# A change to a kernel

A Trainium2 kernel in raw Bass. Each change is traced through the code before it is run; then its result is given, and at the end why.

## The inputs

From the reference program:

~~~python
D_MODEL = 1024
BATCH = 1
SEQ = 256
DEPTH = 2
RMS_EPS = 1e-6
GLA_HEADS = 4
GLA_KEY_DIM = 64
GLA_VALUE_DIM = 128
GLA_GATE_RANK = 16
GLA_GATE_NORMALIZER = 16.0
GLA_CHUNK = 64
LRU_WIDTH = 512
LRU_BLOCKS = 8
LRU_CONV_WIDTH = 4
LRU_C = 8.0
DIL_PATTERNS = ((128, 1), (512, 4), (2048, 16))
N_PATTERNS = 3
DIL_HEADS = 4
DIL_HEAD_DIM = 128
ATTN_BLOCK = 128
ROPE_THETA = 500000.0
ROPE_DIMS = DIL_HEAD_DIM // 4
N_BRANCHES = 3
BRANCH_WIDTH = 512
N_EXPERTS = 16
N_GROUPS = 4
EXPERTS_PER_GROUP = N_EXPERTS // N_GROUPS
TOPK_GROUPS = 1
TOP_K = 2
EXPERT_FF = 512
MOE_BLOCK = 256
IN_SPLITS = (GLA_HEADS * GLA_KEY_DIM, GLA_HEADS * GLA_KEY_DIM, GLA_HEADS * GLA_VALUE_DIM,
             GLA_HEADS * GLA_VALUE_DIM, GLA_GATE_RANK, LRU_WIDTH, LRU_WIDTH,
             3 * N_PATTERNS * DIL_HEADS * DIL_HEAD_DIM, N_BRANCHES * D_MODEL)
IN_COLS = sum(IN_SPLITS)
kernel_name = 'hybrid_gla_rglru_dilated_moe'
~~~

The reference program's inputs, by name, type and shape:

~~~text
x: float32 [1, 256, 1024]
positions: int32 [1, 256]
norm1_gain: float32 [2, 1024]
w_in: float32 [2, 1024, 10256]
gla_gate_up: float32 [2, 16, 256]
gla_gate_bias: float32 [2, 256]
gla_out_gain: float32 [2, 128]
lru_conv_w: float32 [2, 4, 512]
lru_conv_b: float32 [2, 512]
lru_w_a: float32 [2, 8, 64, 64]
lru_b_a: float32 [2, 512]
lru_w_x: float32 [2, 8, 64, 64]
lru_b_x: float32 [2, 512]
lru_lambda: float32 [2, 512]
q_norm_gain: float32 [2, 128]
k_norm_gain: float32 [2, 128]
w_branch: float32 [2, 3, 512, 1024]
w_out: float32 [2, 1024, 1024]
norm2_gain: float32 [2, 1024]
router_w: float32 [1024, 16]
router_b: float32 [16]
w_gate: float32 [2, 16, 1024, 512]
w_up: float32 [2, 16, 1024, 512]
w_down: float32 [2, 16, 512, 1024]
~~~

## The kernel

This version passes the check below. Parts that the changes do not touch are left out, as marked.

~~~python
from contextlib import ExitStack
import numpy as np
import concourse.bass as bass
from concourse import mybir
F32 = mybir.dt.float32
F32R = mybir.dt.float32r
I32 = mybir.dt.int32
ALU = mybir.AluOpType
ACT = mybir.ActivationFunctionType
AX = mybir.AxisListType
P = 128
D = 1024
T = 256
NT = T // P
DC = D // P
DEPTH = 2
# ... lines 17 to 20 left out
WC = W // P
# ... lines 22 to 27 left out
NE, NG, FF = 16, 4, 512
FC = FF // P
CAP = 64
PAIRS = NE // 2
NPASS = T // CAP
UNIT = 4096
BLK = 1024
RING = 9
MIX_RING = 3
BASE = 1
# ... lines 38 to 51 left out
                  ("in", C_G + 2048), ("in", C_G + 2560), ("branch", 2),
                  ("out", 0), ("out", 1)])
MIX_USES = [len(MIXER_UNITS[s::MIX_RING]) for s in range(MIX_RING)]
# ... lines 55 to 61 stand in the diff
             ("g", 1, 0), ("p", 1, 0), ("g", 1, 1), ("p", 1, 1),
             ("g", 2, 0), ("g", 2, 1), ("p", 2, 0), ("p", 2, 1))
# ... lines 64 to 67 left out
PIECES = 4
PIECE = UNIT // PIECES
PLAN = [(J_VA + k, k, n) for k in range(J_G - J_VA) for n in range(PIECES)]
# ... lines 71 to 79 left out
    return max(i for i, (j, _, _) in enumerate(PLAN) if j == job)
def unit_pieces(unit):
    return max(i for i, (_, k, _) in enumerate(PLAN) if k == unit) + 1
# ... lines 83 to 85 left out
    out, at = {}, 0
    for name, width in widths:
# ... lines 88 to 100 left out
def build(nc, x, positions, const, par, gain1, gain2, w_mix, w_gate, w_up, w_down, out):
    with ExitStack() as ctx:
        def sb(name, shape, dt=F32):
            return ctx.enter_context(nc.sbuf_tensor(name, shape, dt))
        class Signal:
            def __init__(self, name, per, base=0):
                self.sem = ctx.enter_context(nc.semaphore(name))
                self.per = per
                self.base = base
            def at(self, l, k):
                return l * self.per + k + self.base
        def sem(name):
            return ctx.enter_context(nc.semaphore(name))
        ring = sb("ring", [P, MIX_RING, UNIT])
        with nc.sbuf_tensor("w_hi", [P, PIECES, PIECE], F32R) as w_hi, \
                nc.sbuf_tensor("w_lo", [P, PIECES, PIECE], F32R) as w_lo:
            pass
        ring_down = sb("ring_down", [P, 2, UNIT])
        with nc.sbuf_tensor("br_hi", [P, 2, BLK], F32R) as br_hi, nc.sbuf_tensor("br_lo", [P, 2, BLK], F32R) as br_lo:
            pass
        ring_up = sb("ring_up", [P, UNIT])
        with nc.sbuf_tensor("below_selT", [P, 4 * BLK + 512], F32), nc.sbuf_tensor("selT", [P, 2, T], F32R) as selT, \
                nc.sbuf_tensor("below_ys", [P, BLK], F32), nc.sbuf_tensor("ys_hi", [P, D], F32R) as ys_hi, \
                nc.sbuf_tensor("ys_lo", [P, D], F32R) as ys_lo, nc.sbuf_tensor("below_sel", [P, 6 * BLK], F32), \
                nc.sbuf_tensor("sel", [P, NT, 4 * CAP], F32R) as sel:
            pass
        arena = sb("arena", [P, 16 * BLK])
        with nc.sbuf_tensor("hn_hi", [P, NT, D], F32R) as hn_hi:
# ... lines 129 to 131 left out
        with nc.sbuf_tensor("hT_hi", [P, DC, T], F32R) as hT_hi, nc.sbuf_tensor("hT_lo", [P, DC, T], F32R) as hT_lo:
            pass
        ring_odd = sb("ring_odd", [P, UNIT])
        xs = sb("xs", [P, NT, D])
# ... lines 136 to 145 left out
        small = sb("small", [P, 96])
# ... lines 147 to 149 left out
        slotp = [ctx.enter_context(nc.psum_tensor(f"slot{i}", [P, 1024], F32)) for i in range(2)]
        M0 = ctx.enter_context(nc.psum_tensor("M0", [P, 1024], F32))
        M1 = ctx.enter_context(nc.psum_tensor("M1", [P, 1024], F32))
# ... lines 153 to 158 left out
        def blk(i, n=1, off=0, width=None):
            a = i * BLK + off
            return arena[:, a:a + (width or n * BLK)]
# ... lines 162 to 164 left out
        eps, one = c("eps"), c("one")
# ... lines 166 to 196 left out
        hTs = blk(4, width=FC * P)
        rank2 = blk(5, off=736, width=NE * NT).rearrange("p (e t) -> p e t", e=NE)
        gw2 = blk(5, off=768, width=NE * NT).rearrange("p (e t) -> p e t", e=NE)
        gslot = blk(5, off=800, width=2)
        def rt(i, n=NT * NE):
            return blk(5, off=32 * i, width=n)
        ss, sd, rinv = small[:, 0:2], small[:, 2:4], small[:, 4:6]
        etot = small[:, 6:14]
        asum, arinv = small[:, 14:22], small[:, 30:38]
        grinv = small[:, 85:93]
# ... lines 207 to 212 stand in the diff
        cmp4 = small[0:1, 70:74]
        mxc = small[0:1, 74:75]
        loaded = [sem(f"loaded{s}") for s in range(RING)]
        mix_loaded = [sem(f"mix_loaded{s}") for s in range(MIX_RING)]
        consts_in, more_consts_in, pos_in, x_out = sem("consts_in"), sem("more_consts_in"), sem("pos_in"), sem("x_out")
        x_in = [sem(f"x_in{t}") for t in range(NT)]
        quarter = [sem(f"quarter{n}") for n in range(PIECES)]
        gain1_in = sem("gain1_in")
        par_in, gain2_in = sem("par_in"), sem("gain2_in")
# ... lines 222 to 228 stand in the diff
        mg_hi_ready, mg_lo_ready = Signal("mg_hi_ready", 2), Signal("mg_lo_ready", 2)
        hT_hi_ready = Signal("hT_hi_ready", 2 * NT)
# ... lines 231 to 236 stand in the diff
        rw_ready, parts_ps, parts_sb = Signal("rw_ready", 1), Signal("parts_ps", NT), Signal("parts_sb", NT)
        zero_one_ready, group_known = sem("zero_one_ready"), Signal("group_known", 1)
        low_ps, low_sb, z_ps = Signal("low_ps", 1), Signal("low_sb", 1), Signal("z_ps", 1)
        z_abs, decay_exp, decay_ln = Signal("z_abs", 1), Signal("decay_exp", 1), Signal("decay_ln", 1)
        cum_ready, exps_ready, gqk_ready = Signal("cum_ready", 1), Signal("exps_ready", 1), Signal("gqk_ready", 1)
# ... lines 242 to 257 left out
        logit_ps, rt_max, rt_exp = Signal("logit_ps", 1), Signal("rt_max", 1), Signal("rt_exp", 1)
        member_ready, rank_ps, count_ps = (Signal(n, 1) for n in ("member_ready", "rank_ps", "count_ps"))
        chosen_sum = Signal("chosen_sum", 1)
        hn_hi_ready, hn_lo_ready = Signal("hn_hi_ready", NT), Signal("hn_lo_ready", NT + 1)
        sel_ready, sel_hot, xg_ps, xg_sb = sem("sel_ready"), sem("sel_hot"), sem("xg_ps"), sem("xg_sb")
# ... lines 263 to 276 stand in the diff
            return 6 * it + 4 + USED_BASE
        def pair_done(it):
            return 6 * it + 6 + USED_BASE
# ... lines 280 to 290 left out
        def source(i):
            _, k, n = PLAN[i]
            if MIXER_UNITS[k][0] == "branch":
                view = ring[:, k % MIX_RING, :].rearrange("p (c n) -> p c n", c=WC)
                half, n = n // 2, n % 2
                return view[:, 2 * n:2 * n + 2, half * 512:(half + 1) * 512]
            view = in_layout(i, ring[:, k % MIX_RING, :])
            if len(view.shape) == 2:
                return view[:, n * PIECE:(n + 1) * PIECE]
            width = view.shape[2] // PIECES
            return view[:, :, n * width:(n + 1) * width]
        def piece_of(parts, i):
            return in_layout(i, parts[:, i % PIECES, :])
        @block.sync
        def _(sp):
            x_tiles = x.rearrange("b (t p) d -> p (b t) d", p=P)
            sp.dma_start(cst[:, 0:NFIRST], const[:, 0:NFIRST]).then_inc(consts_in, 16)
            for t in range(NT):
                sp.dma_start(xs[:, t, :], x_tiles[:, t, :]).then_inc(x_in[t], 16)
# ... lines 310 to 323 left out
            sp.dma_start(cst[:, NFIRST:], const[:, NFIRST:]).then_inc(more_consts_in, 16)
            mixer_unit(0, 2)
# ... lines 326 to 332 stand in the diff
                def couple(slot, pair, stage, half):
                    src = (w_gate, w_up, w_down)[stage][l:l + 1, bass.ds(pair, 1), half:half + 1]
# ... lines 335 to 368 left out
                for q in range(RING, COUPLES):
                    sp.wait_ge(half_used, 6 * start + q - RING + 1 + USED_BASE)
# ... lines 371 to 376 left out
                end = sp.value_load(pairs_end[0:1, 0:1], min_val=PAIRS * (l + 1), max_val=DEPTH * NPASS * PAIRS)
                with sp.If(end > start + PAIRS):
                    with sp.Fori(start + PAIRS, end, 2) as it:
                        for c in range(12):
                            sp.wait_ge(half_used, 6 * it + max(c - RING + 1, 0) + USED_BASE)
                            settle(sp)
                            couple(c % RING, it // 2 % (PAIRS // 2) * 2 + c // 6, c % 6 // 2, c % 2)
                start = end
                if l + 1 < DEPTH:
                    for k, slot in ((0, RING0), (2, RING2), (1, RING1)):
                        sp.wait_ge(half_used, 6 * end - 12 + (slot + 1 if slot >= 3 else slot + RING + 1) + USED_BASE)
                        settle(sp)
# ... lines 389 to 399 stand in the diff
        @block.tensor
        def _(pe):
# ... lines 402 to 407 stand in the diff
            pe.wait_ge(consts_in, 16)
            def keep_busy(n):
                for _ in range(n):
                    mm(M0[:, 768:768 + P], ident, ident, start=True, stop=True)
            start = 0
            for l in range(DEPTH):
                def taken_wait(j):
                    pe.wait_ge(taken[j % 2].sem, taken[j % 2].at(l, j // 2 + 1))
# ... lines 416 to 424 stand in the diff
                        last.then_inc((norm1_half, job_done)[half].sem, 1)
                def first_values():
                    o = slotp[J_VA % 2]
                    for half in range(2):
                        for t in range(NT):
# ... lines 430 to 440 stand in the diff
                                                  w[:, n, cc * 512:(cc + 1) * 512], start=n == cc == k == 0,
                                                  stop=n == PIECES - 1 and cc == 1 and k == 2)
# ... lines 443 to 451 left out
                def router_parts(t):
                    for half in range(2):
# ... lines 454 to 457 left out
                        for cc in range(4 * half, 4 * half + 4):
                            g = cc % 4 * LOW
                            last = mm(M0[g:g + LOW, t * 512:t * 512 + P], rwg[:, cc, :], hT[:, cc, t * P:(t + 1) * P],
                                      start=half == 0, stop=half == 1, skip_group_check=True)
                    last.then_inc(parts_ps.sem, 1)
                def stay_busy(n):
# ... lines 464 to 470 stand in the diff
                    ends = i == last_piece(PLAN[i][0])
                    last.then_inc(job_done.sem if ends else piece_used.sem, 1)
                def channel_major(j, h_hi, h_lo, middle=None):
                    pieces = [i for i in range(len(PLAN)) if PLAN[i][0] == j]
# ... lines 475 to 477 left out
                    for n, i in enumerate(pieces):
                        parts = parts_of(i, h_hi, h_lo)
# ... lines 480 to 487 left out
                            middle()
                def time_major(j, h_hi=hT_hi, h_lo=hT_lo, between=None):
# ... lines 490 to 496 stand in the diff
                                for k, (w, h) in enumerate(((hi, h_hi), (hi, h_lo), (lo, h_hi))):
                                    last = mm(o[:, t * 512:(t + 1) * 512], h[:, 2 * n + cc, t * P:(t + 1) * P],
# ... lines 499 to 503 left out
                if l == 0:
                    keep_busy(6)
# ... lines 506 to 518 stand in the diff
                pe.wait_ge(par_in, 16 * l + 16)
                if l == 0:
                    pe.wait_ge(more_consts_in, 16)
# ... lines 522 to 538 left out
                def lru_gates(name, dst):
                    wv = q(name).rearrange("p (c n) -> p c n", c=WC)
# ... lines 541 to 552 left out
                for hh in range(2):
                    for g in range(2):
                        for t in range(NT):
                            cols = slice(g * T + t * P, g * T + (t + 1) * P)
# ... lines 557 to 695 left out
                for cc in range(WC):
                    parts = parts_of(piece0 + cc, hT_hi, hT_lo)
# ... lines 698 to 728 left out
                mm(M1[:, NE:2 * NE], ones_r[:, :], member[:, 0:NE], start=False, stop=True,
                   skip_group_check=True).then_inc(rank_ps.sem, 1)
                mm(M1[:, 512:512 + NE], ones_r[:, :], member[:, 0:NE], start=True, stop=False, skip_group_check=True)
                mm(M1[:, 512:512 + NE], ones_r[:, :], member[:, NE:2 * NE], start=False, stop=True,
                   skip_group_check=True).then_inc(count_ps.sem, 1)
                stay_busy(3)
                G0, G1 = slotp
                def gather(quad, r, first=False):
# ... lines 737 to 739 left out
                    for c2 in range(2):
                        cc = 2 * r + c2
                        o = G0[:, bank * 512 + c2 * 256:bank * 512 + (c2 + 1) * 256]
                        for t in range(NT):
                            for k, part in enumerate((hn_hi, hn_lo)):
                                if first and r in (0, 2) and c2 == 0 and t == k == 1:
                                    pe.wait_ge(hn_lo_ready.sem, hn_lo_ready.at(l, NT + r // 2))
                                last = mm(o, part[:, t, cc * P:(cc + 1) * P], sel[:, t, :],
                                          start=t == k == 0, stop=t == NT - 1 and k == 1)
# ... lines 749 to 755 stand in the diff
                    for half in range(2):
                        for k, part in enumerate((ys_hi, ys_lo)):
# ... lines 758 to 763 stand in the diff
                    gather(start // 2, r, first=True)
                def weights(c, q, it, late):
                    slot = c % RING if late else q % RING
                    pe.wait_ge(loaded[slot], couple_loaded_late(l, it, c) if late else couple_loaded(l, start, q))
                    return slot_mem(slot).rearrange("p (e n) -> p e n", e=2)
                def pair(it, odd, n=None, first=False):
                    late = n is None
                    it0 = it - odd if late else None
                    for stage in range(2):
# ... lines 773 to 778 stand in the diff
                                for i in range(2):
                                    at = (2 * odd + i) * CAP
                                    last = mm(M0[i * CAP:(i + 1) * CAP, stage * FF:(stage + 1) * FF],
                                              xgT[:, cc, at:at + CAP], wv[:, i, cc % 4 * FF:(cc % 4 + 1) * FF],
# ... lines 783 to 799 left out
                    if not first:
                        mix(it, 1 - odd, it // 2 + odd, 1)
                        if not odd:
# ... lines 803 to 822 stand in the diff
                        for r in range(4):
                            gather((start + n) // 2, r)
                    pair(start + n, n % 2, n, first=n == 0)
                    if n == PAIRS - 4:
                        pe.wait_ge(pairs_known, l + 1)
                        settle(pe)
                        end = pe.value_load(pairs_end[0:1, 0:1], min_val=PAIRS * (l + 1), max_val=DEPTH * NPASS * PAIRS)
                with pe.Fori(start + PAIRS - 2, end, 2) as it:
                    pe.wait_ge(sel_hot, it // 2 + 1 + l)
                    for r in range(4):
# ... lines 833 to 840 stand in the diff
            A = nc.scalar.activation
            act.dma_start(pos_i[:, :], positions.rearrange("b (t p) -> p (b t)", p=P),
# ... lines 843 to 845 left out
            for l in range(DEPTH):
                high_parts = [0]
                def split_ahead(j, n):
                    for i in range(high_parts[0], min(last_piece(j) + n + 1, len(PLAN))):
                        _, k, _ = PLAN[i]
                        slot = k % MIX_RING
                        if k == 0:
                            act.wait_ge(quarter[i], 16 * (l + 1))
                        elif all(PLAN[b][1] != k for b in range(i)):
                            act.wait_ge(mix_loaded[slot], arrivals(slot, l, k // MIX_RING + 1))
                        if i >= PIECES:
                            before = i - PIECES
                            if before == last_piece(PLAN[before][0]):
                                act.wait_ge(job_done.sem, job_done.at(l, PLAN[before][0] + 1))
                            else:
                                act.wait_ge(piece_used.sem, piece_used.at(l, pieces_used(before)))
                        A(piece_of(w_hi, i), source(i), ACT.Copy).then_inc(hi_ready.sem, 1)
                        high_parts[0] = i + 1
                def done(j):
                    split_ahead(j, PIECES - 1)
                    act.wait_ge(job_done.sem, job_done.at(l, j + 1))
                    return slotp[j % 2]
                def warm_sqrt():
# ... lines 869 to 887 stand in the diff
                        act.wait_ge(ready.sem, ready.at(l, (t if half == 0 else J_NORM1 + t) + 1))
# ... lines 889 to 895 stand in the diff
                A(spz, spz, ACT.Exp, scale=-1.0).then_inc(lam_exp.sem, 1)
                o = done(J_VA)
                A(va, o[:, :], ACT.Copy).then_inc(taken[J_VA % 2].sem, 1)
                act.wait_ge(low_ps.sem, low_ps.at(l, 1))
                A(h0(0, T), M0[:, 512:512 + T], ACT.Copy).then_inc(low_sb.sem, 1)
# ... lines 901 to 903 left out
                A(qk_ch[:, 512:1024], o[:, 512:1024], ACT.Copy).then_inc(taken[J_QK % 2].sem, 1)
                split_ahead(J_QK, PIECES - 2)
                act.wait_ge(z_abs.sem, z_abs.at(l, 1))
                A(cum, cum, ACT.Exp, scale=-1.0).then_inc(decay_exp.sem, 1)
                act.wait_ge(decay_exp.sem, decay_exp.at(l, 1))
                A(cum, cum, ACT.Ln, bias=one).then_inc(decay_ln.sem, 1)
# ... lines 910 to 915 left out
                A(k_dec, la, ACT.Exp, scale=-1.0 / 16).then_inc(exps_ready.sem, 1)
# ... lines 917 to 926 left out
                for cc in range(WC):
                    w = A(gate_r[:, cc * T:(cc + 1) * T], M1[:, cc * T:(cc + 1) * T], ACT.Sigmoid,
                          bias=q("b_a")[:, cc:cc + 1])
# ... lines 930 to 932 left out
                for cc in range(WC):
                    w = A(gate_i[:, cc * T:(cc + 1) * T], M0[:, cc * T:(cc + 1) * T], ACT.Sigmoid,
                          bias=q("b_x")[:, cc:cc + 1])
# ... lines 936 to 938 left out
                for cc in range(WC):
                    A(tanh_y[:, cc * T:(cc + 1) * T], gate_r[:, cc * T:(cc + 1) * T], ACT.Tanh,
                      scale=sp_pos[:, cc:cc + 1])
                split_ahead(J_OG, 3)
                for cc in range(WC):
                    w = A(gate_r[:, cc * T:(cc + 1) * T], gate_r[:, cc * T:(cc + 1) * T], ACT.Exp,
                          scale=sp_neg[:, cc:cc + 1])
# ... lines 946 to 956 left out
                A(tanh_y, tanh_y, ACT.Sqrt).then_inc(lru_sqrt.sem, 1)
                def take_qk(u):
# ... lines 959 to 962 left out
                    A(qk_raw[u], o[:, :], ACT.Copy).then_inc(taken[j % 2].sem, 1)
                    split_ahead(j, PIECES)
                def qk_stats(u):
# ... lines 966 to 976 left out
                    A(asd[u % 2], asum, ACT.Sqrt, bias=eps, scale=1.0 / DH).then_inc(att_sd.sem, 1)
# ... lines 978 to 980 left out
                A(kdT, M0[:, 0:512], ACT.Copy).then_inc(kdT_sb.sem, 1)
# ... lines 982 to 986 left out
                A(gsq, M1[:, :], ACT.Square).then_inc(go_sq.sem, 1)
                take_qk(3)
                act.wait_ge(gmean_ps.sem, gmean_ps.at(l, 1))
                A(grinv, M0[:, 0:NT * HG], ACT.Sqrt, bias=eps).then_inc(grms.sem, 1)
                qk_stats(3)
                def branch_high(n):
# ... lines 993 to 996 left out
                    A(br_hi[:, n % 2, :], br[n], ACT.Copy).then_inc(br_hi_ready.sem, 1)
                for u in range(6):
# ... lines 999 to 1002 left out
                    elif j < J_G:
# ... lines 1004 to 1006 left out
                        A(v_att[u - 2], o[:, :], ACT.Copy).then_inc(taken[j % 2].sem, 1)
                        split_ahead(j, PIECES)
                    for n in ((), (0, 1), (2,), (3,), (4,), (5,))[u]:
                        act.wait_ge(attT_ps.sem, attT_ps.at(l, n + 1))
                        A(qk_raw[n], (M0, M1)[n % 2][:, :], ACT.Copy).then_inc(attT_sb.sem, 1)
# ... lines 1012 to 1018 left out
                for i in range(len(GATE_JOBS)):
# ... lines 1020 to 1034 left out
                    if 0 <= s < STEPS:
# ... lines 1036 to 1039 left out
                        A(probT[:, 0:wide], M1[:, 0:wide], ACT.Copy).then_inc(probT_sb.sem, 1)
# ... lines 1041 to 1054 left out
                    if s < STEPS:
# ... lines 1056 to 1059 left out
                        A(prob[:, 0:wide], sc[:, 0:wide], ACT.Exp, bias=anegm, scale=ASCALE,
                          accum_out=aden).then_inc(sc_exp.sem, 1)
# ... lines 1062 to 1064 left out
                def high_part(t):
                    act.wait_ge(rinv_ready.sem, rinv_ready.at(l, t + 1))
                    A(hn_hi[:, t, :], xs[:, t, :], ACT.Copy, scale=rinv[:, t:t + 1]).then_inc(hn_hi_ready.sem, 1)
# ... lines 1068 to 1079 left out
                A(small[:, 84:85], eps, ACT.Exp)
                act.wait_ge(rt_max.sem, rt_max.at(l, 1))
                A(rt(2), rt(1), ACT.Exp).then_inc(rt_exp.sem, 1)
                A(small[:, 93:94], eps, ACT.Silu)
# ... lines 1084 to 1109 stand in the diff
            setup = [0]
            def first(ins):
# ... lines 1112 to 1125 left out
            for bits in (8, 8, 8, 24):
                scale = 2.0 ** (bits - 1 - np.floor(np.log2(abs(rest))))
                part = np.rint(rest * scale) / scale
# ... lines 1129 to 1135 left out
            v.tensor_scalar(cosb[:, :, :], cosb[:, :, :], float(np.pi / 2), None, ALU.add).then_inc(setup_act, 1)
            start = 0
            for l in range(DEPTH):
# ... lines 1139 to 1148 left out
                def inverse_rms(n, t):
                    dve.wait_ge(rms_sd.sem, rms_sd.at(l, NT * n + t + 1))
                    link(v.reciprocal(rinv[:, t:t + 1], sd[:, t:t + 1]))
# ... lines 1152 to 1167 stand in the diff
                                           in1=gain_b[:, cols], op0=ALU.mult, op1=ALU.mult).then_inc(xn_ready.sem, 1)
                def first_hT_low(t, half):
                    dve.wait_ge(hT_hi_ready.sem, hT_hi_ready.at(l, 2 * t + half + 1))
                    part = hT_hi[:, 4 * half:4 * half + 4, t * P:(t + 1) * P]
                    v.tensor_tensor(hT_lo[:, 4 * half:4 * half + 4, t * P:(t + 1) * P],
                                    slotp[t][:, half * 512:(half + 1) * 512].rearrange("p (c t) -> p c t", c=4), part,
                                    ALU.subtract).then_inc((hT_lo_half.sem, taken[t].sem)[half], 1)
# ... lines 1175 to 1177 left out
                normed(0, 1)
                inverse_rms(0, 1)
# ... lines 1180 to 1191 stand in the diff
                                       op1=ALU.max).then_inc(lam_abs.sem, 1)
                split_ahead(J_VA, 0)
                dve.wait_ge(lam_exp.sem, lam_exp.at(l, 1))
                link(v.tensor_scalar(sps, spz, 2.0, None, ALU.add))
# ... lines 1196 to 1265 left out
                def qk_norm(u):
# ... lines 1267 to 1287 left out
                    v.tensor_tensor(x2, tmp[2], tmp[3], ALU.add).then_inc(att_in.sem, 1)
# ... lines 1289 to 1338 left out
                def merged_low(half):
                    dve.wait_ge(mg_hi_ready.sem, mg_hi_ready.at(l, half + 1))
                    rows = slice(half * WC, (half + 1) * WC)
                    v.tensor_tensor(hT_lo[:, rows, :],
                                    (M0, M1)[half][:, :].rearrange("p (c t) -> p c t", c=WC),
                                    hT_hi[:, rows, :], ALU.subtract).then_inc(mg_lo_ready.sem, 1)
                for i in range(len(GATE_JOBS)):
# ... lines 1346 to 1365 left out
                    if kind == "p":
# ... lines 1367 to 1372 left out
                        else:
# ... lines 1374 to 1377 left out
                            v.tensor_tensor(mg, mg, by_tile, ALU.add).then_inc(merged_ready.sem, 1)
# ... lines 1379 to 1390 left out
                    v.tensor_copy(before_r[:, :], c("before")).then_inc(zero_one_ready, 1)
                    v.tensor_copy(ones_r[:, :], ones).then_inc(zero_one_ready, 1)
                def add_out(t):
                    j = J_OUT + t
                    o = done(j)
                    v.tensor_tensor(xs[:, t, :], xs[:, t, :], o[:, :], ALU.add).then_inc(taken[j % 2].sem, 1)
                def inverse(t):
                    dve.wait_ge(rms_sd.sem, rms_sd.at(l, NT + t + 1))
                    v.reciprocal(rinv[:, t:t + 1], sd[:, t:t + 1]).then_inc(rinv_ready.sem, 1)
# ... lines 1400 to 1408 left out
                v.scalar_tensor_tensor(out=hn_lo[:, 0, :], in0=xs[:, 0, :], scalar=rinv[:, 0:1], in1=hn_hi[:, 0, :],
                                       op0=ALU.mult, op1=ALU.subtract).then_inc(hn_lo_ready.sem, 1)
# ... lines 1411 to 1414 left out
                def router_part(t):
                    dve.wait_ge(parts_ps.sem, parts_ps.at(l, t + 1))
                    v.tensor_copy(lparts[t], M0[:, t * 512:t * 512 + P]).then_inc(parts_sb.sem, 1)
# ... lines 1418 to 1439 left out
                v.tensor_tensor(e16(1), e16(1), per_tile(red[0]), ALU.subtract).then_inc(rt_max.sem, 1)
# ... lines 1441 to 1481 left out
                v.tensor_reduce(red[5], e16(3), AX.X, ALU.add).then_inc(chosen_sum.sem, 1)
# ... lines 1483 to 1487 left out
                def choose(e, base):
                    v.tensor_tensor(hot, c("iota")[:, bass.ds(base, CAP)].unsqueeze(1).unsqueeze(1)
                                    .broadcast_to((P, NT, 4, CAP)),
                                    rank2[:, bass.ds(e, 4), :].rearrange("p e t -> p t e").unsqueeze(3)
                                    .broadcast_to((P, NT, 4, CAP)), ALU.is_equal).then_inc(sel_hot, 1)
                def weigh(it, e):
                    dve.wait_ge(sel_hot, it // 2 + 1 + l)
                    v.tensor_tensor(selw.rearrange("p t (e s) -> p t e s", e=4), hot,
                                    gw2[:, bass.ds(e, 4), :].rearrange("p e t -> p t e").unsqueeze(3)
                                    .broadcast_to((P, NT, 4, CAP)), ALU.mult).then_inc(sel_ready, 1)
# ... lines 1498 to 1531 left out
                end = dve.value_load(pairs_end[0:1, 0:1], min_val=PAIRS * (l + 1), max_val=DEPTH * NPASS * PAIRS)
                def add_mix(n, t):
                    dve.wait_ge(mix_ps, NT * n + t)
                    v.tensor_tensor(xs[:, t, :], xs[:, t, :], (slotp[1], M1)[t][:, :], ALU.add)\
                        .then_inc(x_add[t], 1)
                def pair(it, odd, n=None, first=False):
                    dve.wait_ge(silu_ready, it + 1)
                    dve.wait_ge(half_used, up_done(it))
                    v.tensor_tensor(hs, silu_g, M0[:, FF:2 * FF], ALU.mult).then_inc(h_ready, 1)
                    if not first:
                        for t in range(NT):
                            add_mix(it, t)
                    if not odd:
                        dve.wait_ge(selT_ps, it // 2 + 1)
                        wT = slotp[0][:, 512:1024].rearrange("p (i t) -> p i t", i=2)
                        v.tensor_scalar(selT[:, :, :], wT, 0.0, None, ALU.is_gt)
# ... lines 1548 to 1559 stand in the diff
                            take_gather((start + n) // 2, r)
                    pair(start + n, n % 2, n, first=n == 0)
                with dve.Fori(start + PAIRS - 2, end, 2) as it:
                    for r in range(4):
# ... lines 1564 to 1573 stand in the diff
    k = np.zeros((P, NCONST), np.float32)
    def put(name, value):
        a, b = CONST[name]
# ... lines 1577 to 1601 left out
def parameters(a):
    k = np.zeros((DEPTH, P, NPAR), np.float32)
    for l in range(DEPTH):
# ... lines 1605 to 1607 left out
        def cols(v):
# ... lines 1609 to 1636 left out
        for u, (kind, at) in enumerate(MIXER_UNITS):
# ... lines 1638 to 1641 left out
def kernel(**inputs):
# ... lines 1643 to 1652 left out
    for name in ("w_gate", "w_up", "w_down"):
        rows = a[name].shape[2] // P
        halves = a[name].reshape(DEPTH, PAIRS, 2, 2, rows // 2, P, -1).transpose(0, 1, 3, 5, 2, 4, 6)
# ... lines 1656 to 1663 left out
~~~

## The check

Each version is built for the chip and then run in the instruction-level simulator with its race detector on. The run must end, and the outputs must be finite and agree with the reference within bounds. A version can fail by a data race, a semaphore race, a deadlock, NaN or inf, wrong values, a read of memory that it has not written, or a refusal by the build. The simulator fills memory that was never written with NaN and refuses most reads of bytes that still belong to an earlier tile.

## Change 1, to the kernel above

~~~diff
--- before.py
+++ after.py
@@ -55,7 +55,7 @@
 MIX_USES[0] -= 1
 STAGES = 3
 COUPLES = 2 * STAGES * PAIRS
-USED_BASE, LOADED_BASE = 12, 32
+USED_BASE, LOADED_BASE, Y_BASE = 12, 32, 3
 RING0, RING1, RING2 = 5, 2, 4
 J_NORM1, J_VA, J_QK, J_XB, J_YB, J_OG, J_Q, J_K, J_V, J_G = 0, 2, 3, 4, 5, 6, 7, 10, 13, 16
 GATE_JOBS = (("g", 0, 0), ("p", 0, 0), ("g", 0, 1), ("p", 0, 1),
@@ -207,6 +207,7 @@
         asd = (small[:, 22:30], small[:, 76:84])
         amax, anegm, aden, arden = (small[:, 38 + i:39 + i] for i in range(4))
         posf = small[:, 42:44]
+        ss_left = small[:, 94:96]
         spz, sps, sp2, spp, sp_neg, sp_pos = (small[:, 44 + 4 * i:48 + 4 * i] for i in range(6))
         total_pairs = small[0:1, 68:69]
         npass = small[0:1, 69:70]
@@ -222,7 +223,8 @@
         setup_step, setup_act, rope_ready = sem("setup_step"), sem("setup_act"), sem("rope_ready")
         pairs_known = sem("pairs_known")
         job_done = Signal("job_done", JOBS)
-        hi_ready, lo_ready = Signal("hi_ready", len(PLAN)), Signal("lo_ready", len(PLAN))
+        hi_ready, lo_ready = Signal("hi_ready", len(PLAN)), Signal("lo_ready", len(PLAN) - 1)
+        first_lo = Signal("first_lo", 1)
         piece_used = Signal("piece_used", pieces_used(len(PLAN) - 1))
         br_hi_ready, br_lo_ready = Signal("br_hi_ready", 3), Signal("br_lo_ready", 3)
         mgT_ps = Signal("mgT_ps", 2)
@@ -231,6 +233,7 @@
         norm1_half, hT_lo_half = Signal("norm1_half", NT), Signal("hT_lo_half", NT)
         taken = [Signal(f"taken{i}", JOBS // 2, BASE) for i in range(2)]
         dve_step = Signal("dve_step", 85)
+        rms_part = sem("rms_part")
         rms_sq, rms_sd = Signal("rms_sq", 2 * NT), Signal("rms_sd", 2 * NT)
         xn_ready, rinv_ready = Signal("xn_ready", 2 * NT), Signal("rinv_ready", NT)
         tr_half, hT_half = Signal("tr_half", NT), Signal("hT_half", NT)
@@ -263,14 +266,22 @@
         half_used, silu_ready, h_ready = sem("half_used"), sem("silu_ready"), sem("h_ready")
         hT_ps, hT_sb, selT_ps, selT_sb = sem("hT_ps"), sem("hT_sb"), sem("selT_ps"), sem("selT_sb")
         y_half, y_hi_ready, y_lo_ready = sem("y_half"), sem("y_hi_ready"), sem("y_lo_ready")
-        mix_ps = sem("mix_ps")
+        mix_ps, mix_early = sem("mix_ps"), Signal("mix_early", NT)
+        x_half = [sem(f"x_half{t}") for t in range(NT)]
         x_add = [sem(f"x_add{t}") for t in range(NT)]
         block = ctx.enter_context(nc.Block())
         settled = sem("settled")
         def settle(eng):
             eng.sem_inc(settled, 1)
+        def wait_low(eng, l, i):
+            ready, n = (first_lo, 1) if i == 0 else (lo_ready, i)
+            eng.wait_ge(ready.sem, ready.at(l, n))
         def arrivals(slot, l, k):
             return 16 * (l * MIX_USES[slot] + k - (slot == 0))
+        def y_parts(odd, late):
+            if late and odd:
+                return ((0, 512, slotp[1][:, 0:512]), (512, 768, slotp[1][:, 512:768]), (768, D, M0[:, 0:256]))
+            return ((0, 512, slotp[1][:, 0:512]), (512, D, slotp[1][:, 512:D]))
         def gate_done(it):
             return 6 * it + 2 + USED_BASE
         def up_done(it):
@@ -326,7 +337,9 @@
             start = 0
             for l in range(DEPTH):
                 def unit_used(k):
-                    sp.wait_ge(lo_ready.sem, lo_ready.at(l, unit_pieces(k)))
+                    if k == 0:
+                        wait_low(sp, l, 0)
+                    wait_low(sp, l, unit_pieces(k) - 1)
                 sp.wait_ge(x_add[NT - 1], start + BASE)
                 settle(sp)
                 sp.dma_start(g2[:, :], gain2[l]).then_inc(gain2_in, 16)
@@ -389,11 +402,17 @@
                         mixer_unit(l + 1, k)
                         if k == 0:
                             sp.dma_start(prm[:, :], par[l + 1]).then_inc(par_in, 16)
-            for t in range(NT):
-                sp.wait_ge(x_add[t], start + BASE)
-                settle(sp)
-                sp.dma_start(out.rearrange("b (t p) d -> p (b t) d", p=P)[:, t, :], xs[:, t, :]).then_inc(x_out, 16)
-            sp.wait_ge(x_out, 16 * NT)
+            out_tiles = out.rearrange("b (t p) d -> p (b t) d", p=P)
+            for half in range(2):
+                for t in range(NT):
+                    if half == 0:
+                        sp.wait_ge(x_half[t], DEPTH)
+                    else:
+                        sp.wait_ge(x_add[t], start + BASE)
+                    settle(sp)
+                    cols = slice(half * 512, (half + 1) * 512)
+                    sp.dma_start(out_tiles[:, t, cols], xs[:, t, cols]).then_inc(x_out, 16)
+            sp.wait_ge(x_out, 16 * 2 * NT)
             sp.wait_ge(par_in, 16 * DEPTH)
             sp.wait_ge(gain1_in, 16 * DEPTH)
             sp.wait_ge(gain2_in, 16 * DEPTH)
@@ -402,6 +421,7 @@
             mm = nc.tensor.matmul
             for s in (taken[0].sem, taken[1].sem, *x_add, mix_ps):
                 pe.sem_inc(s, BASE)
+            pe.sem_inc(y_lo_ready, Y_BASE)
             pe.sem_inc(half_used, USED_BASE)
             for s in loaded[0:3]:
                 pe.sem_inc(s, LOADED_BASE)
@@ -416,9 +436,9 @@
                 def open_slot(j):
                     pe.wait_ge(taken[j % 2].sem, taken[j % 2].at(l, j // 2))
                     return slotp[j % 2]
-                def norm1_transposes(t):
+                def norm1_transposes(t, halves=(0, 1)):
                     o = open_slot(J_NORM1 + t)
-                    for half in range(2):
+                    for half in halves:
                         pe.wait_ge(xn_ready.sem, xn_ready.at(l, 2 * t + half + 1))
                         for cc in range(4 * half, 4 * half + 4):
                             last = nc.tensor.transpose(o[:, cc * P:(cc + 1) * P], xn[:, t, cc * P:(cc + 1) * P], ident)
@@ -430,11 +450,13 @@
                             if half == 0:
                                 pe.wait_ge(hT_lo_half.sem, hT_lo_half.at(l, t + 1))
                                 if t == 1:
+                                    if l:
+                                        norm1_transposes(1, (1,))
                                     taken_wait(J_NORM1)
                             else:
                                 taken_wait(J_NORM1 + t)
                             for n in range(2 * half, 2 * half + 2):
-                                pe.wait_ge(lo_ready.sem, lo_ready.at(l, n + 1))
+                                wait_low(pe, l, n)
                                 for cc in range(2):
                                     for k, (w, h) in enumerate(((w_hi, hT_hi), (w_hi, hT_lo), (w_lo, hT_hi))):
                                         last = mm(o[:, t * 512:(t + 1) * 512], h[:, 2 * n + cc, t * P:(t + 1) * P],
@@ -464,7 +486,7 @@
                     for _ in range(n):
                         mm(slotp[1][:, 0:P], ident, ident, start=True, stop=True)
                 def parts_of(i, h_hi, h_lo):
-                    pe.wait_ge(lo_ready.sem, lo_ready.at(l, i + 1))
+                    wait_low(pe, l, i)
                     hi, lo = piece_of(w_hi, i), piece_of(w_lo, i)
                     return (hi, h_hi), (hi, h_lo), (lo, h_hi)
                 def piece_done(i, last):
@@ -490,7 +512,7 @@
                     pieces = [i for i in range(len(PLAN)) if PLAN[i][0] == j]
                     o = open_slot(j)
                     for n, i in enumerate(pieces):
-                        pe.wait_ge(lo_ready.sem, lo_ready.at(l, i + 1))
+                        wait_low(pe, l, i)
                         hi, lo = w_hi[:, i % PIECES, :], w_lo[:, i % PIECES, :]
                         for t in range(NT):
                             for cc in range(2):
@@ -506,13 +528,13 @@
                     pe.wait_ge(x_in[0], 16)
                     keep_busy(2)
                 else:
-                    keep_busy(3)
+                    keep_busy(6)
                 pe.wait_ge(rms_sd.sem, rms_sd.at(l, 1))
                 keep_busy(3)
                 norm1_transposes(0)
                 pe.wait_ge(rms_sd.sem, rms_sd.at(l, NT))
                 keep_busy(1)
-                norm1_transposes(1)
+                norm1_transposes(1, (0,) if l else (0, 1))
                 pe.wait_ge(hT_hi_ready.sem, hT_hi_ready.at(l, 1))
                 keep_busy(2)
                 first_values()
@@ -749,7 +771,7 @@
                     last.then_inc(xg_ps, 1)
                 def mix(n, odd, quads, t):
                     if t == 0:
-                        pe.wait_ge(y_lo_ready, 2 * n)
+                        pe.wait_ge(y_lo_ready, 3 * n + Y_BASE)
                         pe.wait_ge(selT_sb, quads)
                     pe.wait_ge(x_add[1], n)
                     o = (G1, M1)[t]
@@ -758,6 +780,19 @@
                             last = mm(o[:, half * 512:(half + 1) * 512], selT[:, odd, t * P:(t + 1) * P],
                                       part[:, half * 512:(half + 1) * 512], start=k == 0, stop=k == 1)
                     last.then_inc(mix_ps, 1)
+                def last_mix(n, quads):
+                    pe.wait_ge(selT_sb, quads)
+                    pe.wait_ge(x_add[1], n)
+                    for i, (a, b) in enumerate(((0, 512), (512, 768), (768, 1024))):
+                        pe.wait_ge(y_lo_ready, 3 * n - 2 + i + Y_BASE)
+                        for t in range(NT):
+                            for k, part in enumerate((ys_hi, ys_lo)):
+                                last = mm((G1, M1)[t][:, a:b], selT[:, 1, t * P:(t + 1) * P], part[:, a:b],
+                                          start=k == 0, stop=k == 1, skip_group_check=True)
+                            if i == 0:
+                                last.then_inc(mix_early.sem, 1)
+                            elif i == 2:
+                                last.then_inc(mix_ps, 1)
                 pe.wait_ge(hn_lo_ready.sem, hn_lo_ready.at(l, 1))
                 pe.wait_ge(sel_hot, start // 2 + 1 + l)
                 for r in range(4):
@@ -773,6 +808,8 @@
                         for h in range(2):
                             idx = 2 * stage + h
                             wv = weights(6 * odd + idx, None if late else 6 * n + idx, it0, late)
+                            if late and not odd and idx == 0:
+                                pe.wait_ge(y_lo_ready, 3 * it + Y_BASE)
                             for cc in range(4 * h, 4 * h + 4):
                                 if stage == 0 and cc % 4 == 0:
                                     pe.wait_ge(xg_sb, it // 2 * 4 + cc // 2 + 2)
@@ -803,20 +840,22 @@
                             choice_transposes()
                     pe.wait_ge(hT_sb, it + 1)
                     pe.wait_ge(x_add[0], it + BASE)
+                    def down(part, wv, o, a, b):
+                        for f in range(2 * part, 2 * part + 2):
+                            for i in range(2):
+                                at = f % 2 * D
+                                last = mm(o[i * CAP:(i + 1) * CAP, :], hTs[:, f * P + i * CAP:f * P + (i + 1) * CAP],
+                                          wv[:, i, at + a:at + b], start=f == 0, stop=f == FC - 1,
+                                          skip_group_check=True)
+                        return last
                     for part in range(2):
                         wv = weights(6 * odd + 4 + part, None if late else 6 * n + 4 + part, it0, late)
-                        for half in range(2):
-                            for f in range(2 * part, 2 * part + 2):
-                                for i in range(2):
-                                    at = f % 2 * D + half * 512
-                                    last = mm(G1[i * CAP:(i + 1) * CAP, half * 512:(half + 1) * 512],
-                                              hTs[:, f * P + i * CAP:f * P + (i + 1) * CAP],
-                                              wv[:, i, at:at + 512], start=f == 0, stop=f == FC - 1,
-                                              skip_group_check=True)
-                            if half == 1:
+                        for a, b, o in y_parts(odd, late):
+                            last = down(part, wv, o, a, b)
+                            if b == D:
                                 last.then_inc(half_used, 1)
                             elif part == 1:
-                                last.then_inc(y_half, 1)
+                                last.then_inc(y_half, 1 if late and odd else 2)
                 for n in range(PAIRS - 2):
                     if n % 2 == 0 and n:
                         pe.wait_ge(sel_hot, (start + n) // 2 + 1 + l)
@@ -833,8 +872,7 @@
                         gather(it // 2, r)
                     pair(it, 0)
                     pair(it + 1, 1)
-                for t in range(NT):
-                    mix(end, 1, end // 2, t)
+                last_mix(end, end // 2)
                 start = end
         @block.scalar
         def _(act):
@@ -869,19 +907,32 @@
                     A(small[:, 84:85], eps, ACT.Sqrt)
                 def norm_stats(n, t):
                     A(blk(5 + t), xs[:, t, :], ACT.Square, accum_out=ss[:, t:t + 1]).then_inc(rms_sq.sem, 1)
-                    act.wait_ge(rms_sq.sem, rms_sq.at(l, NT * n + t + 1))
+                    act.wait_ge(rms_sq.sem, rms_sq.at(l, NT * (n + l) + t + 1))
                     A(sd[:, t:t + 1], ss[:, t:t + 1], ACT.Sqrt, bias=eps, scale=1.0 / D).then_inc(rms_sd.sem, 1)
-                if l:
+                def norm_stats_by_half(t):
+                    act.wait_ge(x_half[t], l)
+                    A(blk(14 + t, width=512), xs[:, t, 0:512], ACT.Square, accum_out=ss_left[:, t:t + 1])\
+                        .then_inc(rms_sq.sem, 1)
+                    act.wait_ge(rms_sq.sem, rms_sq.at(l, 2 * t + 1))
+                    A(ss_left[:, t:t + 1], ss_left[:, t:t + 1], ACT.Identity, bias=eps, scale=1.0 / D)\
+                        .then_inc(rms_part, 1)
+                    act.wait_ge(x_add[t], start + BASE)
+                    A(blk(14 + t, off=512, width=512), xs[:, t, 512:D], ACT.Square, accum_out=ss[:, t:t + 1])\
+                        .then_inc(rms_sq.sem, 1)
+                    act.wait_ge(rms_sq.sem, rms_sq.at(l, 2 * t + 2))
+                    act.wait_ge(rms_part, t + 1)
+                    A(sd[:, t:t + 1], ss[:, t:t + 1], ACT.Sqrt, bias=ss_left[:, t:t + 1], scale=1.0 / D)\
+                        .then_inc(rms_sd.sem, 1)
+                if l == 0:
+                    warm_sqrt()
+                else:
                     split_ahead(J_VA, 1 - PIECES)
-                warm_sqrt()
-                if l:
-                    split_ahead(J_VA, 2 - PIECES)
                 for t in range(NT):
                     if l == 0:
                         act.wait_ge(x_in[t], 16)
+                        norm_stats(0, t)
                     else:
-                        act.wait_ge(x_add[t], start + BASE)
-                    norm_stats(0, t)
+                        norm_stats_by_half(t)
                 for t in range(NT):
                     for half in range(2):
                         ready = (norm1_half, job_done)[half]
@@ -889,7 +940,7 @@
                         A(hT_hi[:, 4 * half:4 * half + 4, t * P:(t + 1) * P],
                           slotp[t][:, half * 512:(half + 1) * 512].rearrange("p (c t) -> p c t", c=4), ACT.Copy)\
                             .then_inc(hT_hi_ready.sem, 1)
-                    split_ahead(J_VA, 1 - PIECES + t)
+                    split_ahead(J_VA, 1 + l - PIECES + t)
                 split_ahead(J_VA, 0)
                 act.wait_ge(par_in, 16 * l + 16)
                 act.wait_ge(lam_abs.sem, lam_abs.at(l, 1))
@@ -1084,26 +1135,34 @@
                 act.wait_ge(pairs_known, l + 1)
                 settle(act)
                 end = act.value_load(pairs_end[0:1, 0:1], min_val=PAIRS * (l + 1), max_val=DEPTH * NPASS * PAIRS)
-                def pair(it, odd):
+                def pair(it, odd, late=False):
                     act.wait_ge(half_used, gate_done(it))
                     A(silu_g, M0[:, 0:FF], ACT.Silu).then_inc(silu_ready, 1)
                     act.wait_ge(hT_ps, it + 1)
                     A(hTs, slotp[0][:, 0:FC * P], ACT.Copy).then_inc(hT_sb, 1)
+                    if late and odd:
+                        warm_sqrt()
                     act.wait_ge(selT_sb, it // 2 + 1)
-                    for half in range(2):
-                        s = slice(half * 512, (half + 1) * 512)
-                        if half:
+                    parts = y_parts(odd, late)
+                    for i, (a, b, o) in enumerate(parts):
+                        if b == D:
                             act.wait_ge(half_used, pair_done(it))
                         else:
-                            act.wait_ge(y_half, it + 1)
-                        A(ys_hi[:, s], slotp[1][:, s], ACT.Copy, scale=gslot[:, odd:odd + 1])\
-                            .then_inc(y_hi_ready, 1)
+                            act.wait_ge(y_half, 2 * it + i + 4 - len(parts))
+                        A(ys_hi[:, a:b], o, ACT.Copy, scale=gslot[:, odd:odd + 1])\
+                            .then_inc(y_hi_ready, 2 if i and len(parts) == 2 else 1)
                 for n in range(PAIRS - 2):
                     pair(start + n, n % 2)
                 with act.Fori(start + PAIRS - 2, end, 2) as it:
-                    pair(it, 0)
-                    pair(it + 1, 1)
+                    pair(it, 0, late=True)
+                    pair(it + 1, 1, late=True)
                 start = end
+        @block.gpsimd
+        def _(pool):
+            for l in range(1, DEPTH):
+                pool.wait_ge(hi_ready.sem, hi_ready.at(l, 1))
+                nc.gpsimd.tensor_tensor(piece_of(w_lo, 0), source(0), piece_of(w_hi, 0), ALU.subtract)\
+                    .then_inc(first_lo.sem, 1)
         @block.vector
         def _(dve):
             v = nc.vector
@@ -1152,16 +1211,14 @@
                 def first_low(l):
                     dve.wait_ge(hi_ready.sem, hi_ready.at(l, 1))
                     v.tensor_tensor(piece_of(w_lo, 0), source(0), piece_of(w_hi, 0), ALU.subtract)\
-                        .then_inc(lo_ready.sem, 1)
-                low_parts = [0]
+                        .then_inc(first_lo.sem, 1)
+                low_parts = [1]
                 def split_ahead(j, n):
                     for i in range(low_parts[0], min(last_piece(j) + n + 1, len(PLAN))):
                         dve.wait_ge(hi_ready.sem, hi_ready.at(l, i + 1))
                         v.tensor_tensor(piece_of(w_lo, i), source(i), piece_of(w_hi, i), ALU.subtract)\
                             .then_inc(lo_ready.sem, 1)
                         low_parts[0] = i + 1
-                if l:
-                    low_parts[0] = 1
                 def normed(t, half):
                     cols = slice(half * 512, (half + 1) * 512)
                     v.scalar_tensor_tensor(out=xn[:, t, cols], in0=xs[:, t, cols], scalar=rinv[:, t:t + 1],
@@ -1180,12 +1237,17 @@
                 normed(1, 0)
                 first_hT_low(0, 0)
                 normed(1, 1)
-                split_ahead(J_VA, 1 - PIECES)
-                first_hT_low(0, 1)
-                first_hT_low(1, 0)
-                split_ahead(J_VA, 2 - PIECES)
+                if l == 0:
+                    first_low(0)
+                    first_hT_low(0, 1)
+                    first_hT_low(1, 0)
+                    split_ahead(J_VA, 2 - PIECES)
+                else:
+                    split_ahead(J_VA, 2 - PIECES)
+                    first_hT_low(1, 0)
+                    first_hT_low(0, 1)
+                    split_ahead(J_VA, 3 - PIECES)
                 first_hT_low(1, 1)
-                split_ahead(J_VA, 2 - PIECES)
                 dve.wait_ge(par_in, 16 * l + 16)
                 v.memset(xpad[:, :, 0:TAPS - 1], 0.0).then_inc(pad_ready.sem, 1)
                 v.scalar_tensor_tensor(out=spz, in0=q("lam"), scalar=-1.0, in1=q("lam"), op0=ALU.mult,
@@ -1548,12 +1610,12 @@
                         v.tensor_reduce(gslot, wT, AX.X, ALU.add).then_inc(selT_sb, 1)
                         select(it + 2) if n is None else select(it + 2, 2 * n + 4)
                     dve.wait_ge(selT_sb, it // 2 + 1)
-                    for half in range(2):
-                        s = slice(half * 512, (half + 1) * 512)
-                        dve.wait_ge(y_hi_ready, 2 * it + half + 1)
-                        v.scalar_tensor_tensor(out=ys_lo[:, s], in0=slotp[1][:, s], scalar=gslot[:, odd:odd + 1],
-                                               in1=ys_hi[:, s], op0=ALU.mult, op1=ALU.subtract)\
-                            .then_inc(y_lo_ready, 1)
+                    parts = y_parts(odd, n is None)
+                    for i, (a, b, o) in enumerate(parts):
+                        dve.wait_ge(y_hi_ready, 3 * it + (i + 1 if len(parts) == 3 else 2 * i + 1))
+                        v.scalar_tensor_tensor(out=ys_lo[:, a:b], in0=o, scalar=gslot[:, odd:odd + 1],
+                                               in1=ys_hi[:, a:b], op0=ALU.mult, op1=ALU.subtract)\
+                            .then_inc(y_lo_ready, 2 if i and len(parts) == 2 else 1)
                 for n in range(PAIRS - 2):
                     if n % 2 == 0 and n:
                         for r in range(4):
@@ -1564,10 +1626,14 @@
                         take_gather(it // 2, r)
                     pair(it, 0)
                     pair(it + 1, 1)
-                if l + 1 < DEPTH:
-                    first_low(l + 1)
-                for t in range(NT):
-                    add_mix(end, t)
+                for t, half in ((0, 0), (0, 1), (1, 0), (1, 1)) if l + 1 < DEPTH else ((0, 0), (1, 0), (0, 1), (1, 1)):
+                    if half == 0:
+                        dve.wait_ge(mix_early.sem, mix_early.at(l, t + 1))
+                    else:
+                        dve.wait_ge(mix_ps, NT * end + t)
+                    cols = slice(half * 512, (half + 1) * 512)
+                    v.tensor_tensor(xs[:, t, cols], xs[:, t, cols], (slotp[1], M1)[t][:, cols], ALU.add)\
+                        .then_inc((x_half[t], x_add[t])[half], 1)
                 start = end
                 assert step[0] == dve_step.per, step[0]
 def constants(router_w, router_b):
~~~

### Trace

1. Hunks in order.
 - Adds `Y_BASE` = 3 and `ss_left` = `small[:, 94:96]`.
 - `lo_ready` now has period `len(PLAN) - 1`; `first_lo`, `rms_part`, `mix_early`, `x_half` and `wait_low` are new.
 - `y_parts` splits y of a late odd pair over slotp[1] 0:512, 512:768 and M0 0:256.
 - SP: `unit_used` goes through `wait_low`; output in four DMAs.
 - PE: `y_lo_ready` base, split norm1 transposes in layer 1, `last_mix`, `down`, a gate wait, `y_half` by 1 or 2.
 - ACT: `norm_stats_by_half`, earlier `warm_sqrt`, three-part y copies.
 - Pool: low part of piece 0 in layer 1.
 - DVE: new order of low parts, three-part y, final adds by half.

2. Does the `lo_ready` renumbering hold? DVE starts `low_parts = [1]`, so piece i is its i-th increment, and `wait_low` asks `at(l, i)`. Piece 0 uses `first_lo`: DVE makes it 1 in layer 0, Pool makes it 2 in layer 1. `unit_used(0)` waits for both; units 1 and up do not contain piece 0. Counts agree.

3. Can two engines incrementing `first_lo` be confused? Pool waits `hi_ready.at(1,1)`, which ACT raises after its whole layer 0, behind PE work that waited `first_lo` at 1. The two increments are ordered.

4. Does Pool write w_lo piece 0 too early? w_hi and w_lo lie over ring_down, which holds expert weights. ACT's last y part waits `half_used, pair_done(it)`, then ACT splits piece 0 and raises `hi_ready`. PE has therefore finished every down matmul. `source(0)` is behind ACT's wait on `quarter[0]`. ACT overwrites w_hi piece 0 with piece 4 only after PE's use, and PE waited `first_lo`. The operands are all SBUF, so the Trainium skill's rule that GpSimd cannot access PSUM is kept.

5. y counts. `y_half` gains 2 per pair: 1+1 for three parts, 2 for two. ACT waits 2it+1 and 2it+2 for three parts, 2it+2 for two. `y_hi_ready` gains 1+1+1 or 1+2; DVE waits 3it+1, +2, +3 or 3it+1, 3it+3. `y_lo_ready` gains the same on base 3. `mix(n)` waits 3n+3: for n = 1 the base plus pair 0's three. `last_mix` for end = 8 waits 25, 26, 27 = 3+21+1, +2, +3. All match.

6. Is an increment of 2 on a compute instruction legal? The Trainium skill's key constraints say compute semaphores step by 1, and that DMA ones step by 16. Here `last.then_inc(y_half, ... else 2)`, the ACT copy and the DVE subtraction use 2. The printed builder calls take an amount, and no printed check limits it; this stays a residual risk of refusal.

7. M0 0:256 as y storage. The old content is the gate, read by ACT's Silu. PE waits `hT_sb, it + 1` before `down`; ACT's hTs copy comes after Silu, and its `hT_ps` input depends on DVE having waited `silu_ready`. The next gate write, idx 0 of a late even pair, waits `3 * it + Y_BASE`, so the previous odd pair's y is fully read. DVE's up read in M0 bank 1 is over before `down`. Closed.

8. Bank conflicts in `last_mix`. Part 0 writes bank 0 of G1 while ACT or DVE may read y 512:768 in bank 1 or M0. Part 1 writes bank 1 only after y part 1 is consumed. Part 2 fills G1 768:1024 while DVE adds half 0 from bank 0. In M1 the split is the same. `start=True` at 768 clears bits for a bank whose 512:768 group is finished, and the skill says data stays. M1 is free, and G1 is free of earlier mix sums, because `x_add[1]` >= end means base 1 plus end-1 adds.

9. Final adds. `mix_early` gains 2 per layer; waits t+1 match. `mix_ps` before the last mix is 1+2(end-1); t = 0 needs 2·end and t = 1 needs 2·end+1, as waited. `x_half[t]` is 1 after layer 0 and 2 after layer 1; ACT waits l = 1 and SP waits DEPTH = 2. `x_add` final value is end+1 = start+BASE. Earlier xs adds are ordered through PE's `x_add` waits. SP's second half reads disjoint columns and the closing wait is 64, the full sum of four DMAs.

10. rms counts. Layer 0 gives 2+2 `rms_sq`. Layer 1 gives four by halves, then norm 2 waits NT*(1+1)+t+1 = 5, 6. `at(1,5)` = 9 = 4+4+1. `rms_sd` stays at 4 per layer. `rms_part` reaches 1 and 2. Each same-engine read of `ss_left` or `ss` follows a semaphore wait. Columns 94:96 fit in 96 and miss column 93.

11. Does the squares' dump into `blk(14 + t)` hit live data? From the aliases, sel is the first 512 columns of blk 14. Its last gather is before PE's last pair, and DVE's speculative `select(it + 2)` is before the last odd pair. ACT waits `x_half[t]`, behind both. The places of xn and the gain are left out; during t = 1 DVE may write xn tile 0, so only those lines could expose an overlap with blk 15. Old blk 5 and 6 hold gslot and ys_hi, the latter still in use at this early moment.

12. Deadlock in layer 1's start. ACT splits piece 0, stats, then hT_hi of t = 0, piece 1, hT_hi(1,0), hT_hi(1,1), piece 2. PE does transposes(0) and half 0 of tile 1, then first_values t = 0 needing pieces 0 and 1. DVE gives (0,0), piece 1, (1,0), (0,1), piece 2, (1,1). PE at t = 1 waits `hT_lo_half` 2, which only needs the tile 1 half 0 transposes already issued, then issues half 1 (xn_ready 4, made by `normed(1, 1)`), raising `job_done` to layer value 2. ACT's (1,1) then runs, piece 2 follows, and DVE finishes. `taken_wait(J_NORM1)` is met by (0,1), which stands before DVE's wait for piece 2. No cycle.

13. Is the split transpose safe on PSUM? Half 1 goes to slotp[1] bank 1 while readers of half 0 use bank 0; xs adds from slotp[1] ended before `rms_sd`. In layer 0, `first_low(0)` then piece 1 repeats the old order. `link` calls are unchanged, so `dve_step` still ends at 85.

14. Weighing. No certain fault is found. The riskiest new access is y in M0 0:256 against the next gate matmul, closed by `pe.wait_ge(y_lo_ready, 3 * it + Y_BASE)`. Left over are the increment of 2 and the unseen place of xn. The forecast is a pass.

Verdict before the run: it passes the check (chance of passing: 77 in 100).

### Result

The version passed the check. It also gave the right result on a Trainium2 chip.

## Why change 1 passed

A near version deadlocked:

~~~text
DeadlockException: Deadlock detected!
simulate(): machine quiescent with 34 timeline(s) still parked — deadlock:
  core 0 I-6570: parked on SemWait { wait: SyncWait { sync_type: semaphore, id: 129, ant_name: Some("job_done"), wait_mode: sem_ge_imm, wait_value: Some(2), wait_reg: None }, receive_overhead_ns: 8 }
  core 0 I-69: parked on SemWait { wait: SyncWait { sync_type: semaphore, id: 131, ant_name: Some("lo_ready"), wait_mode: sem_ge_imm, wait_value: Some(3), wait_reg: None }, receive_overhead_ns: 0 }
[cut]
~~~

From that version to this one:

~~~diff
--- before.py
+++ after.py
@@ -451,5 +451,6 @@
                                 pe.wait_ge(hT_lo_half.sem, hT_lo_half.at(l, t + 1))
                                 if t == 1:
-                                    norm1_transposes(1, (1,))
+                                    if l:
+                                        norm1_transposes(1, (1,))
                                     taken_wait(J_NORM1)
                             else:
@@ -534,5 +535,5 @@
                 pe.wait_ge(rms_sd.sem, rms_sd.at(l, NT))
                 keep_busy(1)
-                norm1_transposes(1, (0,))
+                norm1_transposes(1, (0,) if l else (0, 1))
                 pe.wait_ge(hT_hi_ready.sem, hT_hi_ready.at(l, 1))
                 keep_busy(2)
~~~

The rule is in the code: PE must issue the transposes that raise `job_done` before it waits for a low part that lies behind that signal.

In layer 0, ACT splits piece 0 after tile 0, then runs tile 1's second `hT_hi` copy, which waits `job_done.at(0, 2)` = 2. Only then does `split_ahead(J_VA, 1 + l - PIECES + t)` reach piece 1. In `first_values`, PE at t = 0 waits for pieces 0 and 1.

The near version issued only half 0 of tile 1 beforehand, leaving half 1 for t = 1. So PE waited for low piece 1, DVE for its high part, ACT for `job_done` 2, and PE had not issued the transposes that raise it. The message shows `job_done` at 2, which is ACT's wait. It also shows `lo_ready` at 3, which fits SP's `unit_used(0)`, likely a follower; PE's and DVE's waits are cut.

`norm1_transposes(1, (0,) if l else (0, 1))` issues both halves first in layer 0. In layer 1 the `+ l` makes ACT split piece 1 after tile 0, ahead of tile 1's copies, so deferring half 1 is safe.

The trace in hindsight. The forecast was right. Step 12 decided the start of layer 1: piece 1 comes before tile 1's copies, and half 1 is issued at t = 1. The layer 0 chain, where the near version hung, was not walked; step 13 only compared DVE's order there, and the final weighing named the M0 reuse instead. The result settles the doubt of step 6: the builder accepted increments of 2, and the run on the chip was right. Step 11 left open where xn lies, on left-out lines; this run showed no fault from it.

To carry over. When half of a producer's work is moved behind a consumer's wait, walk each engine's order in every layer separately, since a layer-dependent argument such as `1 + l - PIECES + t` can make the move safe in one layer and a deadlock in another.
